# A change to a kernel

A Trainium2 kernel in raw Bass for eight cores. Each change is traced through the code before it is run; then its result is given, and at the end why.

## The inputs

From the reference program:

~~~python
D_MODEL = 1024
BATCH = 32
SEQ = 256
DEPTH = 2
DEC_BATCH = 2
DEC_SEQ = 4096
PAST_LEN = 256
GRID_W = 64
N_MIXERS = 2
N_ATTN_LAYERS = (DEPTH + N_MIXERS - 1) // N_MIXERS
N_CONV_LAYERS = DEPTH // N_MIXERS
HEAD_DIM = 64
N_HEADS = D_MODEL // HEAD_DIM
N_KV_HEADS = 4
GROUP = N_HEADS // N_KV_HEADS
WINDOW = 128
BLOCK = 128
ROPE_THETA = 10000.0
CONV_WIDTH = 31
CONV_PAD = (CONV_WIDTH - 1) // 2
D_FF = 4 * D_MODEL
N_MOD = 6
DN_ALPHA = (2.0 * DEPTH) ** 0.25
DN_BETA = (8.0 * DEPTH) ** -0.25
LN_EPS = 1e-5
NEG_INF = -1e30
ATTN_SCALE = HEAD_DIM ** -0.5
def setup_inputs(seed: int = 0) -> dict:
    key = jax.random.key(seed)
    ks = jax.random.split(key, 32)
    f32 = jnp.float32
    D = D_MODEL
    nrm = lambda k, shape, s: jax.random.normal(k, shape, f32) * s
    w_q_k = nrm(ks[0], (N_ATTN_LAYERS, D, (N_HEADS + N_KV_HEADS) * HEAD_DIM), D ** -0.5)
    w_v = nrm(ks[1], (N_ATTN_LAYERS, D, N_KV_HEADS * HEAD_DIM), DN_BETA * D ** -0.5)
    return {
        "x_prompt": nrm(ks[2], (BATCH, SEQ, D), 1.0),
        "x_sample": nrm(ks[3], (DEC_BATCH, DEC_SEQ, D), 1.0),
        "cache_k": nrm(ks[4], (DEC_BATCH, N_ATTN_LAYERS, PAST_LEN, N_KV_HEADS, HEAD_DIM), 1.0),
        "cache_v": nrm(ks[5], (DEC_BATCH, N_ATTN_LAYERS, PAST_LEN, N_KV_HEADS, HEAD_DIM), DN_BETA),
        "c": nrm(ks[6], (DEC_BATCH, D), 1.0),
        "c_ctx": nrm(ks[7], (D,), 1.0),
        "ada_w": nrm(ks[8], (DEPTH, D, N_MOD * D), 0.5 * D ** -0.5),
        "ada_b": nrm(ks[9], (DEPTH, N_MOD * D), 0.02),
        "attn_w_qkv": jnp.concatenate([w_q_k, w_v], axis=-1),
        "attn_w_o": nrm(ks[10], (N_ATTN_LAYERS, D, D), DN_BETA * D ** -0.5),
        "attn_sink": nrm(ks[11], (N_ATTN_LAYERS, N_HEADS), 0.5),
        "conv_pw1_w": nrm(ks[12], (N_CONV_LAYERS, D, 2 * D), D ** -0.5),
        "conv_pw1_b": nrm(ks[13], (N_CONV_LAYERS, 2 * D), 0.02),
        "conv_dw_w": nrm(ks[14], (N_CONV_LAYERS, CONV_WIDTH, D), CONV_WIDTH ** -0.5),
        "conv_dw_b": nrm(ks[15], (N_CONV_LAYERS, D), 0.02),
        "conv_norm_g": 1.0 + nrm(ks[16], (N_CONV_LAYERS, D), 0.02),
        "conv_norm_b": nrm(ks[17], (N_CONV_LAYERS, D), 0.02),
        "conv_pw2_w": nrm(ks[18], (N_CONV_LAYERS, D, D), DN_BETA * D ** -0.5),
        "conv_pw2_b": nrm(ks[19], (N_CONV_LAYERS, D), 0.02),
        "ln1_g": 1.0 + nrm(ks[20], (DEPTH, D), 0.02),
        "ln1_b": nrm(ks[21], (DEPTH, D), 0.02),
        "mlp_w1": nrm(ks[22], (DEPTH, D, D_FF), D ** -0.5),
        "mlp_b1": nrm(ks[23], (DEPTH, D_FF), 0.02),
        "mlp_w2": nrm(ks[24], (DEPTH, D_FF, D), DN_BETA * D_FF ** -0.5),
        "mlp_b2": nrm(ks[25], (DEPTH, D), 0.02),
        "ln2_g": 1.0 + nrm(ks[26], (DEPTH, D), 0.02),
        "ln2_b": nrm(ks[27], (DEPTH, D), 0.02),
    }
~~~

## The kernel

This version passes the check below. Parts that the changes do not touch are left out, as marked.

~~~python
import numpy as np
import concourse.bass as bass
import concourse.mybir as mybir
from concourse.bass_utils import run_bass_kernel_spmd
F32 = mybir.dt.float32
BF16 = mybir.dt.bfloat16
AF = mybir.ActivationFunctionType
ALU = mybir.AluOpType
DTSZ = {F32: 4, BF16: 2}
D = 1024
ALPHA = 4.0 ** 0.25
EPS = 1e-5
SCALE = 0.125
VEC_SPECS = [("ada_b0", 48), ("ada_b1", 48), ("ln1_g0", 8), ("ln1_b0", 8), ("ln2_g0", 8), ("ln2_b0", 8),
             ("ln1_g1", 8), ("ln1_b1", 8), ("ln2_g1", 8), ("ln2_b1", 8), ("b1_0", 32), ("b1_1", 32),
             ("b2_0", 8), ("b2_1", 8), ("pw1_b", 16), ("dw_b", 8), ("cn_g", 8), ("cn_b", 8),
             ("pw2_b", 8), ("es", 8), ("valid", 2)]
VOFF = {}
_o = 0
for _n, _c in VEC_SPECS:
    VOFF[_n] = _o
    _o += _c
NVEC = _o
PIECES = ([f"ada{l}_{j}{h}" for l in range(2) for j in range(6) for h in "ab"] + ["kv", "wqa", "wqb", "woa", "wob"] +
          [f"w{i}_{l}_{f}{h}" for l in range(2) for i in (1, 2) for f in range(4) for h in "ab"] +
          ["pvala", "pvalb", "pgatea", "pgateb", "dg0", "dg1", "pw2a", "pw2b"])
PIDX = {n: i for i, n in enumerate(PIECES)}
class Signal:
    def __init__(self, nc, name, known):
        self.name, self.sem, self.known = name, nc.alloc_semaphore(name), known
        self.count, self.values = 0, {}
    def on(self, event, by=1):
        assert event not in self.values, (self.name, event)
        self.count += by
        self.values[event] = self.count
        return self.sem, by
    def at(self, event):
        return self.known[event] if self.known is not None else 1
class After:
    def __init__(self, engine):
        self.engine, self.passed = engine, {}
    def wait_ge(self, signal, event):
        value = signal.at(event)
        if self.passed.get(signal.name, 0) < value:
            self.passed[signal.name] = value
            self.engine.wait_ge(signal.sem, value)
class Banks:
    def __init__(self, known):
        self.freed, self.known, self.values = [()] * 8, known, {}
    def fill(self, pe_after, bank, group, *freed_by):
        for signal, event in self.freed[bank]:
            pe_after.wait_ge(signal, event)
        assert group not in self.values, group
        self.freed[bank] = freed_by
        self.values[group] = bank
        return bank
    def of(self, group):
        return self.known[group] if self.known is not None else 0
TILES = [[(0, 512), (512, 512)], [(0, 352), (352, 352), (704, 352)]]
OWN0 = [0, 16]
OWN = [[(0, 512), (512, 512)], [(16, 512), (528, 512)]]
NTOK = [1024, 1056]
SEGS = [[(s * 256, 256, s * 286 + 15) for s in range(4)], [(0, 1056, 0)]]
UCOLS = [4 * 286, 1056]
QBLOCKS = [(1, 0, 16, 112)] + [(n + 2, 16 + n * 128, 128, 0) for n in range(8)] + [(10, 1040, 16, 0)]
SWAP16 = [(i + 16) % 32 for i in range(32)]
def tiles(s, stage):
    if (s, stage) == (1, "mlp1"):
        return OWN[1] + [(528, 256), (784, 256)]
    return (OWN if stage in ("pw2", "mlp1") else TILES)[s]
def whole(t):
    return min(t, 1)
def attn_units(s):
    out = []
    if s == 0:
        for jp in range(2):
            for b in range(8):
                out.append((len(out), jp, [("blk", b // 2 * 2), ("blk", b // 2 * 2 + 1)], b * 128, 128, [None, None], 0))
    else:
        for jp in range(2):
            for (e, qcol, nqw, mq0) in QBLOCKS:
                masks = [2 if e == 2 else 0, 3 if e == 9 else 1, None, None, None]
                out.append((len(out), jp, [("blk", e - 1), ("blk", e + 1), ("blk", e), ("ctx", 0), ("ctx", 1)], qcol, nqw, masks, mq0))
    return out
UNITS = [attn_units(0), attn_units(1)]
KEYS = [[(u[0], i) for u in UNITS[s] for i in range(len(u[2]))] for s in range(2)]
PT_SLOTS = 4
TAP_PARTS = [range(6 * i, 6 * i + 6 if i < 4 else 31) for i in range(5)]
def glu_parts(s, a0, tw):
    out, x0 = [], a0
    while x0 < a0 + tw:
        for (c0, ln, u0) in SEGS[s]:
            if c0 <= x0 < c0 + ln:
                e = min(a0 + tw, c0 + ln)
                out.append((x0, e - x0, u0 + x0 - c0))
                x0 = e
                break
    return out
def hids(s, l, f, t, h):
    return [("hid", s, l, f, t, m) for m in range(4 * h, 4 * h + 4)]
def lins(s, stage, f, t, h):
    return [("lin", s, stage, f, t, m) for m in range(4 * h, 4 * h + 4)]
def linear(s, stage):
    return [x for t in range(len(tiles(s, stage))) for h in range(2) for x in lins(s, stage, 0, t, h)]
def mlp(s, l):
    nt = len((TILES, OWN)[l][s])
    blocks = []
    for f in range(4):
        by_tile = [(t, h) for t in range(nt) for h in range(2)]
        by_half = [(t, h) for h in range(2) for t in range(nt)]
        o = [x for t, h in (by_tile if f == 0 else by_half) for x in hids(s, l, f, t, h)]
        if (s, l, f) == (0, 0, 0):
            blocks.append([x for t in range(2) for y in (hids, lins) for h in range(2) for x in (y(s, l, f, t, h) if y is hids else y(s, "mlp0", f, t, h))])
            continue
        o += [x for t, h in (by_tile if f == 3 else by_half) for x in lins(s, f"mlp{l}", f, t, h)]
        if (s, l, f) == (1, 1, 3):
            o = [x for t, parts in ((0, (0,)), (1, (2, 3))) for y in ([x for h in range(2) for x in hids(s, l, f, t, h)], [x for p in parts for h in range(2) for x in lins(s, "mlp1", f, p, h)]) for x in y]
        blocks.append(o)
    return blocks
def glu(s):
    return [("glu", s, t, m) for h in range(2) for t in range(len(TILES[s])) for m in range(4 * h, 4 * h + 4)]
def attn(s, first, per):
    plan = []
    for k, (u, i) in enumerate(KEYS[s]):
        behind = max(3.5 - 0.5 * i, 2) if s == 1 else 2
        at = first + (k + behind) * per
        plan.append((first + k * per, ("sc", s, k)))
        plan.append((at + 0.01, ("pv", s, k)))
        if i == len(UNITS[s][u][2]) - 1:
            plan += [(at + 0.01, ("den", s, u)), (at + 1.02 * per, ("rec", s, u)), (at + 1.7 * per, ("ao", s, u))]
    return plan
def norm(key, first, r1, r2, lag=2):
    plan = [(first + c * r1, ("sq", key, c)) for c in range(8)]
    plan += [(first + c * r1 + lag, ("st", key, c)) for c in range(8)]
    end = first + 7 * r1 + lag
    plan += [(end + 1, ("var", key)), (end + 2, ("rstd", key))]
    plan += [x for p in range(4) for x in ((end + 3 + p * 2 * r2, ("nsub", key, p)), (end + 3 + p * 2 * r2 + 0.9 * r2, ("nrm", key, p)))]
    plan += [(end + 3 + c // 2 * 2 * r2 + 2.2 + c % 2 * 0.9 * r2, ("use", key, c)) for c in range(8)]
    if key[1] in ("wo", "mlp0", "pw2"):
        plan += [(end + 3 + p * 2 * r2 + 3.6, ("res", key, p)) for p in range(4)]
    return plan
def merge(main, *plans):
    todo = sorted((x for p in plans for x in p), key=lambda x: x[0])
    out, i = [], 0
    for n, step in enumerate(main):
        while i < len(todo) and todo[i][0] <= n:
            out.append(todo[i][1])
            i += 1
        out.append(step)
    return out + [x for _, x in todo[i:]]
def after(main, step):
    return main.index(step) + 1
def conv_part(s, work, lead, gap, span, start):
    main, plan, at = [], [], 0
    def other(n):
        nonlocal at
        main.extend(work[at:at + n])
        at += n
# ... lines 159 to 162 left out
        for g in range(2):
            for part in range(len(TAP_PARTS)):
                main.append(("tap", s, o, g, part))
                other(gap)
            other(2)
        main.append(("sec", "D"))
        plan += norm((s, "cn", o), start + len(main) + 1, 1, 1.2 if s == 0 else 1)
        other(span)
    return main, plan, work[at:]
def schedule():
    o = [("sec", "A")]
    o += [("ada", 0, j, h) for j in range(2) for h in range(2)] + [("coef0", 0), ("coef0", 1)]
    for t in range(2):
        o += [("prep0", 0, t)] + [("k", 0, t, m) for m in range(2)] + [("v", 0, b) for b in range(4 * t, 4 * t + 4)]
    for h in range(2):
        o += [("q", 0, t, m) for t in range(2) for m in range(4 * h, 4 * h + 4)] + [("prep0", 1, h)]
    o += [("prep0", 1, 2), ("preph",)]
    main = [("rk", t, m) for t in range(3) for m in range(2)]
    main += [("rk", "halo", m) for m in range(2)] + [("v", 1, b) for b in (0, 1, 10, 11, 2, 3, 4, 5, 6, 7, 8, 9)]
    main += [("rq", t, m) for h in range(2) for t in range(3) for m in range(4 * h, 4 * h + 4)]
    adas = [(x, ("ada", 0, 2 + i // 2, i % 2)) for i, x in enumerate([8, 12.5, 17, 21.5, 26, 30.5, 36, 60])]
    o += [("sec", "B")] + merge(main, attn(0, 1, 1.1), adas, [(39.2, ("masks",))])
    o += [("gate0", 0), ("gate0", 1), ("coef", 1, 0), ("coef", 1, 1)]
    b0 = mlp(0, 0)
    main = linear(0, "wo") + [("idle",)] * 5 + b0[0] + b0[1] + b0[2]
    plans = [norm((0, "wo", 0), 2, 1, 0.6), norm((0, "wo", 1), 15, 1, 0.7, 3.2)]
    plans += [attn(1, 2, 1.0), [(34, ("sec", "C2"))]]
    plans += [[(54 + 4 * i, ("ada", 1, i // 2, i % 2)) for i in range(6)] + [(80, ("coef", 2, 0)), (80, ("coef", 2, 1))]]
    o += [("sec", "C")] + merge(main, *plans)
    c0, b1 = mlp(1, 0), mlp(0, 1)
    main = linear(1, "wo") + b0[3] + c0[0]
    plans = [norm((1, "wo", t), after(main, ("lin", 1, "wo", 0, t, 0)) + 1, 1, 1) for t in range(3)]
    x = after(main, ("lin", 0, "mlp0", 3, 0, 0)) + 1
    plans += [norm((0, "mlp0", 0), x, 1, 1.3), norm((0, "mlp0", 1), x + 11, 1, 1.3)]
    x = after(main, ("hid", 1, 0, 0, 0, 0))
    plans += [[(x + 4 * i, ("ada", 1, 3 + i // 2, i % 2)) for i in range(6)] + [(x + 30, ("coef", 3, 0)), (x + 30, ("coef", 3, 1))]]
    main += glu(0)
    part, plan, rest = conv_part(0, c0[1] + c0[2] + c0[3], 12, 2, 23, len(main))
    main += part
    main += linear(0, "pw2")
    plans += [plan] + [norm((0, "pw2", t), after(main, ("lin", 0, "pw2", 0, t, 7)) + 1 + 6 * t, 1, 1.3) for t in range(2)]
    main += rest
    x = after(main, ("lin", 1, "mlp0", 3, 0, 7)) + 1
# ... lines 206 to 209 left out
    main += part
    main += linear(1, "pw2")
    plans += [plan] + [norm((1, "pw2", t), after(main, ("lin", 1, "pw2", 0, t, 7)) + 1 + 6 * t, 1, 1) for t in range(2)]
    main += rest
# ... lines 214 to 219 left out
def pieces_of(step):
    kind = step[0]
    if kind == "ada":
        return [f"ada{step[1]}_{step[2]}{'ab'[step[3]]}"]
    if kind in ("k", "v", "rk"):
        return ["kv"]
    if kind in ("q", "rq"):
        return ["wq" + "ab"[step[-1] // 4]]
    if kind == "hid":
        _, s, l, f, t, m = step
        return [f"w1_{l}_{f}{'ab'[m // 4]}.{s}"]
    if kind == "lin":
        _, s, stage, f, t, m = step
# ... lines 233 to 239 left out
SLOTS = 5
HOLD = {"ada0_2a": ("preph",), "ada0_2b": ("preph",)}
def place_pieces(steps):
    order, last = [], {}
    for n, step in enumerate(steps):
# ... lines 245 to 248 left out
    free, slot, before, loads = [(-1, i, None) for i in range(SLOTS)], {}, {}, {}
# ... lines 250 to 258 left out
    for n, step in enumerate(steps):
# ... lines 260 to 262 left out
STEPS, SLOT, BEFORE, LAST_USE = place_pieces(schedule())
TAPS = [[n for n, x in enumerate(STEPS) if x[:2] == ("tap", s)] for s in range(2)]
IN_PARTS = {x[1] for n, x in enumerate(STEPS) if x[0] == "load" and any(taps[0] - 12 <= n <= taps[-1] for taps in TAPS)}
def build_program(known=None):
    nc = bass.Bass("TRN2", target_bir_lowering=False)
    dI = lambda n, s: nc.dram_tensor(n, s, F32, kind="ExternalInput").ap()
    dO = lambda n, s: nc.dram_tensor(n, s, F32, kind="ExternalOutput").ap()
    W = dI("W", [len(PIECES), 128, 8, 512])
# ... lines 271 to 284 left out
    def sb(name, shape, dtype):
        return nc.alloc_sbuf_tensor(name, [128] + shape, dtype).ap()
    VEC = sb("VEC", [NVEC], F32)
    MODS = sb("MODS", [2, 48, 2], F32)
    COEF = sb("COEF", [4, 2, 5, 8], F32)
    CTMP = sb("CTMP", [8], F32)
    EPSC = sb("EPSC", [2], F32)
    CIN = sb("CIN", [8, 2], F32)
    SILUC = sb("SILUC", [8, 32], BF16)
    MEANW = sb("MEANW", [128], BF16)
    ONES = sb("ONES", [64], BF16)
    ADAT = sb("ADAT", [4, 32], F32)
    RING = [sb(f"RING{i}", [8, 512], BF16) for i in range(SLOTS)]
    RP = sb("RP", [2, 8, 512], F32)
    H = [sb("HP", [8, 1024], BF16), sb("HS", [8, 1056], BF16)]
    RS_BYTES, X_BYTES = 8 * 1056 * 4, 64 * 1024
    ARENA = sb("ARENA", [(RS_BYTES + X_BYTES) // 4], F32)
    ps = nc.alloc_psum_tensor("ps", [128, 8, 512], F32).ap()
    def view(at, shape, dtype):
        cnt = int(np.prod(shape))
        assert at % 4 == 0 and at + cnt * DTSZ[dtype] <= RS_BYTES + X_BYTES, at
        ap = ARENA[:, at // 4:(at + cnt * DTSZ[dtype] + 3) // 4]
        if dtype != F32:
            ap = ap.bitcast(dtype)[:, 0:cnt]
        if len(shape) > 1:
            names = " ".join(f"d{i}" for i in range(len(shape)))
            ap = ap.rearrange(f"p ({names}) -> p {names}", **{f"d{i}": n for i, n in enumerate(shape)})
        return ap
    RS = view(0, [8, 1056], F32)
    XT = view(0, [3, 8, 352], F32)
    X0 = RS_BYTES
    Q = [view(X0 + 32768, [8, 1024], BF16), view(0, [8, 1056], BF16)]
    KT = [view(X0 + 24576, [2, 1024], BF16), view(16896, [2, 1536], BF16)]
    VA = [view(X0 + 28672, [8, 4, 64], BF16), view(23040, [12, 2, 192], BF16)]
    KC, VC = view(X0 + 64256, [2, 256], BF16), view(32256, [2, 2, 192], BF16)
    XH = view(X0, [8, 512], F32)
    PT = view(X0, [PT_SLOTS, 1024], BF16)
    DEN = view(X0 + 8192, [2, 512], F32)
    RT = [[view(X0 + 12288 + i * 2048, [512], F32) for i in range(2)], [view(X0 + 62848, [352], F32), view(X0 + 61440, [352], F32)]]
    HT = [view(X0 + 12288 + i * 2048, [512], F32) for i in range(3)]
    UP = [view(X0, [8, UCOLS[s]], BF16) for s in range(2)]
    HH = view(X0 + 16384, [8, 512], BF16)
    KOUT = RING[SLOT["ada0_2a"]].rearrange("p c n -> p (c n)").bitcast(F32).rearrange("p (m n) -> p m n", m=2)
    VOUT = RING[SLOT["ada0_2b"]].rearrange("p c n -> p (c n)").bitcast(F32).rearrange("p (b n) -> p b n", b=8)
    ROPE = view(X0 + 49152, [2, 1536], F32)
    ACC = view(X0 + 49152, [8, 512], F32)
    ZB = [view(X0 + 18432 + i * 1024, [512], BF16) for i in range(4)]
    ZQ = [view(X0 + 22528 + i * 1024, [512], BF16) for i in range(4)]
    SG = [view(X0 + 18432 + i * 2048, [512], F32) for i in range(2)]
    RSTD = [view(X0 + 26624 + i * 2048, [512], F32) for i in range(2)]
    MASKS = view(X0 + 47616, [4, 128], BF16)
    HID = [view(X0 + 30720, [8, NTOK[s]], BF16) for s in range(2)]
    def vcol(name, i=0):
        o = VOFF[name] + i
        return VEC[:, o:o + 1]
    def vrange(name, n):
        return VEC[:, VOFF[name]:VOFF[name] + n]
    def cf(sub, cond, k, c):
        return COEF[:, sub, cond, k, c:c + 1]
    def res(s, c, a0, tw):
        return RP[:, a0 // 512, c, 0:tw] if s == 0 else RS[:, c, a0:a0 + tw]
    def z_of(key, c):
        s, stage, t = key
        if stage == "cn":
            return ACC[:, c, :]
        a0, tw = tiles(s, stage)[t]
        return res(s, c, a0, tw)
    def width(key):
        return 512 if key[1] == "cn" else tiles(key[0], key[1])[key[2]][1]
    NEXT = {"wo": ("mlp0", 1), "mlp0": ("pw1", 2), "pw2": ("mlp1", 3)}
    KEY_ORDER = [x[1] for x in STEPS if x[0] == "sq" and x[2] == 0]
    KEY_NO = {key: n for n, key in enumerate(KEY_ORDER)}
    CHUNKS = [(x[1], x[2]) for x in STEPS if x[0] == "sq"]
    CHUNK_NO = {x: n for n, x in enumerate(CHUNKS)}
    PAIRS = [(x[1], x[2] // 2) for x in STEPS if x[0] == "sq" and x[2] % 2 == 1]
    PAIR_NO = {x: n for n, x in enumerate(PAIRS)}
    SC_ORDER = [(x[1], x[2]) for x in STEPS if x[0] == "sc"]
    SC_NO = {x: n for n, x in enumerate(SC_ORDER)}
    DEN_ORDER = [(x[1], x[2]) for x in STEPS if x[0] == "den"]
    HT_ORDER = [x for x in STEPS if x[0] == "hid" and x[1:3] == (0, 0)]
    HT_NO = {x: n for n, x in enumerate(HT_ORDER)}
    GLUS = [x for x in STEPS if x[0] == "glu"]
    GLU_NO = {x: n for n, x in enumerate(GLUS)}
    ADAS = [x for x in STEPS if x[0] == "ada"]
    ROPES = [x for x in STEPS if x[0] in ("rk", "rq")]
    ROPE_BUF = {x: 0 if x[1] == "halo" else n % 2 for n, x in enumerate(ROPES)}
    ROPE_PREV = {x: next((y for y in reversed(ROPES[:n]) if ROPE_BUF[y] == ROPE_BUF[x]), None) for n, x in enumerate(ROPES)}
    made = {}
    def signal(name):
        made[name] = Signal(nc, name, known[0][name] if known else None)
        return made[name]
    vec_in, cond_in, mask_in, rope_in = signal("vec_in"), signal("cond_in"), signal("mask_in"), signal("rope_in")
    w_in = [signal(f"w_in{i}") for i in range(SLOTS)]
    xp_in, xs_in = [signal(f"xp_in{t}") for t in range(2)], [signal(f"xs_in{t}") for t in range(3)]
    xr_in, xh_in, kc_in, vc_in = signal("xr_in"), signal("xh_in"), signal("kc_in"), signal("vc_in")
    k_out, v_out = signal("k_out"), signal("v_out")
    y_out = [signal(f"y_out{i}") for i in range(2)]
    const_set, silu_set, es_set = signal("const_set"), signal("silu_set"), signal("es_set")
    ada_mm, mods_set, coef_set = signal("ada_mm"), signal("mods_set"), signal("coef_set")
    prep_h, prep_r = signal("prep_h"), signal("prep_r")
    ada_turned = signal("ada_turned")
    k_mm, v_mm, q_mm, rope_mm = signal("k_mm"), signal("v_mm"), signal("q_mm"), signal("rope_mm")
    k_set, v_set, q_set = signal("k_set"), signal("v_set"), signal("q_set")
    k_copy, v_copy = signal("k_copy"), signal("v_copy")
    rope_a, rope_b, rope_sin, rope_set = signal("rope_a"), signal("rope_b"), signal("rope_sin"), signal("rope_set")
    sc_mm, exp_set, masked, pv_mm = signal("sc_mm"), signal("exp_set"), signal("masked"), signal("pv_mm")
    den_a, den_set, den_ln, rec_set, ao_a, ao_set = signal("den_a"), signal("den_set"), signal("den_ln"), signal("rec_set"), signal("ao_a"), signal("ao_set")
    lin_mm, acc_set = signal("lin_mm"), signal("acc_set")
    hid_mm, relu_set, hid_a, hid_d = signal("hid_mm"), signal("relu_set"), signal("hid_a"), signal("hid_d")
    ln_sq, ln_cp, ln_mm, ln_msq, ln_var = signal("ln_sq"), signal("ln_cp"), signal("ln_mm"), signal("ln_msq"), signal("ln_var")
    ln_lg, ln_rstd, ln_sub, ln_out = signal("ln_lg"), signal("ln_rstd"), signal("ln_sub"), signal("ln_out")
    gate_mm, val_mm, gate_set, up_set, up_zero = signal("gate_mm"), signal("val_mm"), signal("gate_set"), signal("up_set"), signal("up_zero")
    tap_mm, conv_set, swish_set, fin_set = signal("tap_mm"), signal("conv_set"), signal("swish_set"), signal("fin_set")
    banks = Banks(known[1] if known else None)
    DONE = {"ada": ada_mm, "k": k_mm, "v": v_mm, "q": q_mm, "rk": rope_mm, "rq": rope_mm, "lin": lin_mm, "hid": hid_mm,
            "glu": val_mm, "tap": tap_mm}
    def square_by_dve(step):
        _, s, l, f, t, m = step
        return s == 0 and l == 0
    def hid_ready(step):
        return (hid_d if square_by_dve(step) else hid_a), step
    def pe_program(pe):
        q = After(pe)
        n = {"lin": 0, "st": 0, "po": 0}
        pool = {"A": {"lin": list(range(8)), "po": [], "st": []},
                "B": {"lin": [4, 5], "po": [(2, 3), (6, 7)], "st": []},
                "C": {"lin": [4, 5], "po": [(2, 3)], "st": [(6, 7)]},
                "C2": {"lin": [4, 5], "po": [(2, 3), (6, 7)], "st": []},
                "T": {"lin": [4, 5], "po": [], "st": [(6, 7)]},
                "D": {"lin": [0, 1, 2, 3], "po": [], "st": [(4, 5), (6, 7)]}}
        section = pool["A"]
        def bank(kind):
            n[kind] += 1
            return section[kind][n[kind] % len(section[kind])]
        def weights(p):
            q.wait_ge(w_in[SLOT[p]], p)
            return RING[SLOT[p]]
        for step in STEPS:
            kind = step[0]
            if kind == "sec":
                section = pool[step[1]]
            elif kind == "ada":
                _, l, j, h = step
# ... lines 428 to 434 left out
                i.then_inc(*ada_mm.on(step))
            elif kind == "k" and step[3] == 0:
                _, s, t, m = step
                a0, tw = TILES[0][t]
                slot = weights("kv")
                keys = [("k", 0, t, m) for m in range(2)]
                vals = [("v", 0, blk) for blk in range(4 * t, 4 * t + 4)]
                kb = [banks.fill(q, bank("lin"), x, (k_set, x), (k_copy, x)) for x in keys]
                vb = [banks.fill(q, bank("lin"), x, (v_set, x), (v_copy, x)) for x in vals]
                for kc in range(8):
                    q.wait_ge(prep_h, (0, "qkv", t, kc))
# ... lines 446 to 454 left out
            elif kind == "v" and step[1] == 1:
# ... lines 456 to 458 left out
                if blk in (0, 1, 10, 11):
                    q.wait_ge(prep_h, ("halo", 7))
                    src, c0 = HH, (0, 128, 256, 384)[(0, 1, 10, 11).index(blk)]
                else:
# ... lines 463 to 467 left out
            elif kind == "q":
# ... lines 469 to 475 left out
                i.then_inc(*q_mm.on(step))
            elif kind in ("rk", "rq"):
                _, t, m = step
                slot = weights(pieces_of(step)[0])
                b = banks.fill(q, bank("lin"), step, (rope_b, step))
                src, (a0, tw) = (HH, (0, 512)) if t == "halo" else (H[1], TILES[1][t])
                for kc in range(8):
                    q.wait_ge(prep_h, ("halo", kc) if t == "halo" else (1, "qkv", t, kc))
                    i = pe.matmul(ps[:, b, 0:tw], slot[:, kc, m % 4 * 128:(m % 4 + 1) * 128], src[:, kc, a0:a0 + tw], start=kc == 0, stop=kc == 7)
                i.then_inc(*rope_mm.on(step))
            elif kind == "sc":
                _, s, k = step
                u, i = KEYS[s][k]
                _, jp, keys, qcol, nqw, masks, mq0 = UNITS[s][u]
                blk, e = keys[i]
                if s == 0:
                    q.wait_ge(k_set, ("k", 0, 1, 1))
# ... lines 493 to 496 left out
                for b in range(2):
                    banks.fill(q, b, step + (b,), (exp_set, step))
                for half in range(2):
                    rows = slice(64 * half, 64 * half + 64)
                    k_ap = KC[rows, jp, e * 128:(e + 1) * 128] if blk == "ctx" else KT[s][rows, jp, e * 128:(e + 1) * 128]
                    mm = pe.matmul(ps[:, half, 0:4 * nqw], k_ap, Q[s][rows, 4 * jp:4 * jp + 4, qcol:qcol + nqw], start=True, stop=True)
                mm.then_inc(*sc_mm.on(step))
            elif kind == "pv":
                _, s, k = step
                u, i = KEYS[s][k]
                _, jp, keys, qcol, nqw, masks, mq0 = UNITS[s][u]
                blk, e = keys[i]
                if i == 0:
                    pair = bank("po")
                    for half in range(2):
                        banks.fill(q, pair[half], (("po", "pd")[half], s, u), (ao_set, (s, u)))
                if s == 0:
                    q.wait_ge(v_set, ("v", 0, 7))
                else:
                    q.wait_ge(v_set, ("v", 1, 9))
                    q.wait_ge(vc_in, "vc")
                    q.wait_ge(const_set, "va_ones")
                if masks[i] is None:
                    q.wait_ge(exp_set, ("sc", s, k))
                else:
                    q.wait_ge(masked, ("sc", s, k))
                p_ap = PT[:, SC_NO[(s, k)] % PT_SLOTS, 0:8 * nqw].rearrange("p (j n) -> p j n", j=2)
                first, end = i == 0, i == len(keys) - 1
                if s == 0:
                    for half in range(2):
                        pe.matmul(ps[64 * half:64 * half + 64, pair[0], 0:4 * nqw], VA[0][:, e, 2 * jp + half, :], p_ap[:, half, :], start=first, stop=end)
                    for half in range(2):
                        mm = pe.matmul(ps[64 * half:64 * half + 64, pair[1], 0:4 * nqw], ONES, p_ap[:, half, :], start=first, stop=end)
                else:
                    for half in range(2):
                        mm = pe.matmul(ps[:, pair[half], 0:4 * nqw], (VC if blk == "ctx" else VA[1])[:, e, jp, 64 * half:64 * half + 128], p_ap[:, half, :], start=first, stop=end)
                mm.then_inc(*pv_mm.on(step))
            elif kind == "lin":
                _, s, stage, f, t, m = step
# ... lines 536 to 540 left out
                for kc in range(8):
                    if stage == "wo":
                        q.wait_ge(ao_set, (s, len(UNITS[s]) - 1))
                    elif stage == "pw2":
                        q.wait_ge(swish_set, (s, t, kc))
                    else:
                        q.wait_ge(*hid_ready(("hid", s, int(stage[3]), f, whole(t) if stage == "mlp1" else t, kc)))
                    i = pe.matmul(ps[:, b, 0:tw], slot[:, kc, m % 4 * 128:(m % 4 + 1) * 128], src[:, kc, c0:c0 + tw], start=kc == 0, stop=kc == 7)
                i.then_inc(*lin_mm.on(step))
            elif kind == "hid":
                _, s, l, f, t, m = step
                a0, tw = tiles(s, f"mlp{l}")[t]
# ... lines 553 to 599 left out
    def act_program(act):
        q = After(act)
        q.wait_ge(cond_in, "c")
        act.activation(SILUC.rearrange("p c (a k) -> p c a k", k=2), CIN.unsqueeze(2).to_broadcast([128, 8, 16, 2]), AF.Silu).then_inc(*silu_set.on("silu"))
        q.wait_ge(vec_in, "vec")
        act.activation(vrange("es", 8), vrange("es", 8), AF.Exp).then_inc(*es_set.on("es"))
        q.wait_ge(const_set, "meanw")
        for step in STEPS:
# ... lines 608 to 615 left out
            elif kind == "preph":
                q.wait_ge(xh_in, "x")
                for c in range(8):
                    act.activation(HH[:, c, :], XH[:, c, :], AF.Identity, bias=cf(0, 1, 1, c), scale=cf(0, 1, 0, c)).then_inc(*prep_h.on(("halo", c)))
            elif kind == "k":
                _, s, t, m = step
# ... lines 622 to 624 left out
            elif kind == "v":
                _, s, blk = step
                q.wait_ge(v_mm, step)
                if s == 0:
                    act.activation(VA[0][:, blk, :, :], ps[:, banks.of(step), 0:256].rearrange("p (j d) -> p j d", j=4), AF.Copy).then_inc(*v_set.on(step))
                else:
                    va = VA[1][:, blk, :, :].rearrange("p a (b d) -> p a b d", b=3)[:, :, 0:3:2, :]
                    act.activation(va, ps[:, banks.of(step), 0:256].rearrange("p (a b d) -> p a b d", a=2, b=2), AF.Copy).then_inc(*v_set.on(step))
            elif kind == "sc":
                _, s, k = step
# ... lines 635 to 637 left out
                if no == 0:
                    q.wait_ge(prep_h, ("halo", 7))
                if no >= PT_SLOTS:
                    q.wait_ge(pv_mm, ("pv",) + SC_ORDER[no - PT_SLOTS])
                act.activation(PT[:, no % PT_SLOTS, 0:8 * nqw].rearrange("p (j n) -> p j n", j=2), ps[:, 0:2, 0:4 * nqw], AF.Exp, scale=SCALE).then_inc(*exp_set.on(step))
            elif kind == "rec":
                _, s, u = step
# ... lines 645 to 649 left out
            elif kind == "hid":
# ... lines 651 to 655 left out
                if square_by_dve(step):
                    no = HT_NO[step]
                    if no >= 3:
                        q.wait_ge(hid_d, HT_ORDER[no - 3])
                    else:
                        q.wait_ge(rope_set, ROPES[-1])
# ... lines 662 to 681 left out
            elif kind == "rstd":
                key = step[1]
                rstd = RSTD[KEY_NO[key] % 2][:, 0:width(key)]
                q.wait_ge(ln_var, key)
                act.activation(rstd, rstd, AF.Ln, bias=EPSC[:, 1:2] if key[1] == "wo" else EPSC[:, 0:1]).then_inc(*ln_lg.on(key))
                q.wait_ge(ln_lg, key)
                act.activation(rstd, rstd, AF.Exp, scale=-0.5).then_inc(*ln_rstd.on(key))
# ... lines 689 to 713 left out
    def z_written(key, c):
        s, stage, t = key
        if stage == "cn":
            return conv_set, (s, t, c)
        return acc_set, ("lin", s, stage, 3 if stage[:3] == "mlp" else 0, t, c)
    def dve_program(dve):
# ... lines 720 to 726 left out
        for step in STEPS:
            kind = step[0]
            if kind == "ada":
# ... lines 730 to 735 left out
                q.wait_ge(ada_turned, step)
                dve.tensor_tensor(MODS[:, l, o:o + 4, :], ADAT[:, :, 0:2], VEC[:, c:c + 4].unsqueeze(2).to_broadcast([128, 4, 2]), ALU.add).then_inc(*mods_set.on(step))
            elif kind == "coef0":
                cond = step[1]
                q.wait_ge(mods_set, ("ada", 0, 1, 1))
                dve.tensor_scalar(COEF[:, 0, cond, 0, :], MODS[:, 0, 8:16, cond], 1.0, None, ALU.add).then_inc(*coef_set.on(step + (0,)))
                dve.tensor_copy(COEF[:, 0, cond, 1, :], MODS[:, 0, 0:8, cond]).then_inc(*coef_set.on(step))
            elif kind == "gate0":
                cond = step[1]
                q.wait_ge(mods_set, ("ada", 0, 2, 1))
                dve.tensor_scalar(COEF[:, 0, cond, 4, :], MODS[:, 0, 16:24, cond], 1.0 / ALPHA, None, ALU.mult).then_inc(*coef_set.on(step))
            elif kind == "coef":
                _, sub, cond = step
                l, j0 = sub // 2, sub % 2 * 3
                g, b, bias = {1: ("ln1_g0", "ln1_b0", "b2_0"), 2: ("ln2_g0", "ln2_b0", "pw2_b"), 3: ("ln1_g1", "ln1_b1", "b2_1")}[sub]
                C = lambda k: COEF[:, sub, cond, k, :]
# ... lines 752 to 755 left out
                coef_last.append(step)
                dve.tensor_scalar(CTMP, mod(1), 1.0, None, ALU.add).then_inc(*coef_set.on(step + (0,)))
                dve.tensor_scalar(C(2), vrange(g, 8), ALPHA, None, ALU.mult).then_inc(*coef_set.on(step + (1,)))
                dve.tensor_tensor(C(3), mod(2), vrange(bias, 8), ALU.mult).then_inc(*coef_set.on(step + (2,)))
                dve.tensor_copy(C(4), mod(2)).then_inc(*coef_set.on(step + (3,)))
                q.wait_ge(coef_set, step + (0,))
                dve.tensor_tensor(C(0), CTMP, vrange(g, 8), ALU.mult).then_inc(*coef_set.on(step + (4,)))
                dve.tensor_tensor(C(1), CTMP, vrange(b, 8), ALU.mult).then_inc(*coef_set.on(step + (5,)))
                q.wait_ge(coef_set, step + (2,))
                dve.scalar_tensor_tensor(C(3), vrange(b, 8), ALPHA, C(3), ALU.mult, ALU.add).then_inc(*coef_set.on(step + (6,)))
                q.wait_ge(coef_set, step + (5,))
                dve.tensor_tensor(C(1), C(1), mod(0), ALU.add).then_inc(*coef_set.on(step))
            elif kind == "k":
# ... lines 769 to 771 left out
                dve.tensor_copy(KOUT[:, m, a0:a0 + tw], ps[:, banks.of(step), 0:tw]).then_inc(*k_copy.on(step))
            elif kind == "v" and step[1] == 0:
                q.wait_ge(v_set, step)
                dve.tensor_copy(VOUT[:, step[2], :], ps[:, banks.of(step), 0:256]).then_inc(*v_copy.on(step))
            elif kind == "q":
# ... lines 777 to 780 left out
            elif kind == "preph":
                q.wait_ge(prep_h, (1, "qkv", 2, 7))
                dve.memset(VA[1][:, :, :, 64:128], 1.0).then_inc(*const_set.on("va_ones"))
            elif kind in ("rk", "rq"):
                _, t, m = step
                b, rt = banks.of(step), RT[ROPE_BUF[step]]
                q.wait_ge(rope_mm, step)
                q.wait_ge(rope_in, "rope")
                q.wait_ge(prep_h, ("halo", 7))
                if ROPE_PREV[step] is not None:
                    q.wait_ge(rope_set, ROPE_PREV[step])
                if t == "halo":
                    cos = ROPE[:, 0, :].rearrange("p (a n) -> p a n", n=256)[:, 0:6:5, :]
                    src, t1, t2 = (x.rearrange("p (a n) -> p a n", n=256) for x in (ps[:, b, 0:512], rt[0], rt[1]))
                else:
                    a0, tw = TILES[1][t]
                    cos = ROPE[:, 0, 240 + a0:240 + a0 + tw]
                    src, t1, t2 = ps[:, b, 0:tw], rt[0][:, 0:tw], rt[1][:, 0:tw]
                dve.tensor_tensor(t1, src, cos, ALU.mult).then_inc(*rope_a.on(step))
                dve.stream_shuffle(t2, src, SWAP16).then_inc(*rope_b.on(step))
            elif kind == "sc":
                _, s, k = step
                u, i = KEYS[s][k]
                _, jp, keys, qcol, nqw, masks, mq0 = UNITS[s][u]
                if masks[i] is not None:
                    p_ap = PT[:, SC_NO[(s, k)] % PT_SLOTS, 0:8 * nqw].rearrange("p (g q) -> p g q", g=8)
                    q.wait_ge(mask_in, "masks")
                    q.wait_ge(exp_set, step)
                    dve.tensor_tensor(p_ap, p_ap, MASKS[:, masks[i], mq0:mq0 + nqw].unsqueeze(1).to_broadcast([128, 8, nqw]), ALU.mult).then_inc(*masked.on(step))
            elif kind == "den":
                _, s, u = step
                _, jp, keys, qcol, nqw, masks, mq0 = UNITS[s][u]
                o = VOFF["es"] + 4 * jp
                q.wait_ge(pv_mm, ("pv", s, KEYS[s].index((u, len(keys) - 1))))
                q.wait_ge(es_set, "es")
                no = DEN_ORDER.index((s, u))
                if no > 1:
                    q.wait_ge(ao_set, DEN_ORDER[no - 2])
                if s == 0:
                    dve.tensor_tensor(DEN[:, u % 2, 0:4 * nqw].rearrange("p (g q) -> p g q", g=4), ps[:, banks.of(("pd", s, u)), 0:4 * nqw].rearrange("p (g q) -> p g q", g=4),
                                      VEC[:, o:o + 4].unsqueeze(2).to_broadcast([128, 4, nqw]), ALU.add).then_inc(*den_set.on((s, u)))
                else:
                    for half, bank in enumerate(("po", "pd")):
                        rows, sums = slice(64 * half, 64 * half + 64), slice(64 - 64 * half, 128 - 64 * half)
                        i = dve.tensor_tensor(DEN[rows, u % 2, 0:4 * nqw].rearrange("p (g q) -> p g q", g=4), ps[sums, banks.of((bank, s, u)), 0:4 * nqw].rearrange("p (g q) -> p g q", g=4),
                                              VEC[rows, o:o + 4].unsqueeze(2).to_broadcast([64, 4, nqw]), ALU.add)
                        i.then_inc(*(den_set if half else den_a).on((s, u)))
            elif kind == "ao":
                _, s, u = step
                _, jp, keys, qcol, nqw, masks, mq0 = UNITS[s][u]
                q.wait_ge(rec_set, (s, u))
                if s == 0:
                    dve.tensor_tensor(H[s][:, 4 * jp:4 * jp + 4, qcol:qcol + nqw], ps[:, banks.of(("po", s, u)), 0:4 * nqw].rearrange("p (g q) -> p g q", g=4),
                                      DEN[:, u % 2, 0:4 * nqw].rearrange("p (g q) -> p g q", g=4), ALU.mult).then_inc(*ao_set.on((s, u)))
                else:
                    for half, bank in enumerate(("po", "pd")):
                        rows = slice(64 * half, 64 * half + 64)
                        i = dve.tensor_tensor(H[s][rows, 4 * jp:4 * jp + 4, qcol:qcol + nqw], ps[rows, banks.of((bank, s, u)), 0:4 * nqw].rearrange("p (g q) -> p g q", g=4),
                                              DEN[rows, u % 2, 0:4 * nqw].rearrange("p (g q) -> p g q", g=4), ALU.mult)
                        i.then_inc(*(ao_set if half else ao_a).on((s, u)))
            elif kind == "hid" and square_by_dve(step):
                _, s, l, f, t, m = step
                a0, tw = TILES[0][t]
                b = banks.of(step)
                q.wait_ge(relu_set, step)
                dve.scalar_tensor_tensor(HID[0][:, m, a0:a0 + tw], ps[:, b, 0:tw], vcol(f"b1_{l}", f * 8 + m), HT[HT_NO[step] % 3][:, 0:tw],
                                         ALU.add, ALU.mult).then_inc(*hid_d.on(step))
            elif kind == "lin":
                _, s, stage, f, t, m = step
# ... lines 850 to 861 left out
                else:
                    q.wait_ge(prep_r, (s, stage, t, m))
                dve.scalar_tensor_tensor(r, ps[:, banks.of(step), 0:tw], cf(sub, s, 4, m), r, ALU.mult, ALU.add).then_inc(*acc_set.on(step))
            elif kind == "var":
                key = step[1]
# ... lines 867 to 877 left out
            elif kind == "nrm":
                _, key, p = step
                rstd = RSTD[KEY_NO[key] % 2][:, 0:width(key)]
                for c in (2 * p, 2 * p + 1):
                    z = z_of(key, c)
                    q.wait_ge(ln_sub, key + (c,))
                    dve.tensor_tensor(z, z, rstd, ALU.mult).then_inc(*ln_out.on(key + (c,)))
            elif kind == "glu":
                _, s, t, m = step
                a0, tw = TILES[s][t]
                if t == 0 and m == 0:
                    if s == 0:
                        q.wait_ge(pv_mm, ("pv", 1, len(KEYS[1]) - 1))
                        q.wait_ge(rope_set, ROPES[-1])
                        q.wait_ge(ao_set, (1, len(UNITS[1]) - 1))
                        q.wait_ge(hid_d, HT_ORDER[-1])
                    else:
                        q.wait_ge(tap_mm, ("tap", 0, 1, 1, 4))
# ... lines 896 to 908 left out
                if s == 1 and t == 2 and m == 7:
                    q.wait_ge(up_set, step)
                    dve.tensor_scalar(UP[1][:, :, 0:16], UP[1][:, :, 0:16], vcol("valid", 0), None, ALU.mult).then_inc(*up_set.on("edge0"))
                    dve.tensor_scalar(UP[1][:, :, 1040:1056], UP[1][:, :, 1040:1056], vcol("valid", 1), None, ALU.mult).then_inc(*up_set.on("edges"))
            elif kind == "tap" and step[4] == 4:
                _, s, o, g, part = step
# ... lines 915 to 919 left out
                for i in range(4):
                    c = g * 4 + i
                    dve.tensor_scalar(ACC[:, c, :], ps[:, banks.of(("tap", s, o, g, i)), 0:512], vcol("dw_b", c), None, ALU.add).then_inc(*conv_set.on((s, o, c)))
    def pool_program(pool):
        q = After(pool)
        for step in STEPS:
            kind = step[0]
            if kind == "load":
# ... lines 928 to 935 left out
                if p in IN_PARTS:
                    for c in range(0, 6, 2):
                        pool.dma_start(out=RING[SLOT[p]][:, c:c + 2, :], in_=src[:, c:c + 2, :]).then_inc(*w_in[SLOT[p]].on((p, c), 16))
                    pool.dma_start(out=RING[SLOT[p]][:, 6:8, :], in_=src[:, 6:8, :]).then_inc(*w_in[SLOT[p]].on(p, 16))
                else:
                    pool.dma_start(out=RING[SLOT[p]], in_=src).then_inc(*w_in[SLOT[p]].on(p, 16))
                if p == "kv":
                    pool.dma_start(out=RP[:, 1, :, :], in_=xP[:, 1, :, :]).then_inc(*xp_in[1].on("x", 16))
            elif step == ("masks",):
                q.wait_ge(pv_mm, ("pv", 0, len(KEYS[0]) - 1))
                pool.dma_start(out=MASKS, in_=masks_d).then_inc(*mask_in.on("masks", 16))
            elif kind == "preph":
                q.wait_ge(prep_h, (1, "qkv", 2, 7))
                pool.dma_start(out=KC, in_=kctx_d).then_inc(*kc_in.on("kc", 16))
                pool.dma_start(out=VC, in_=vctx_d).then_inc(*vc_in.on("vc", 16))
                q.wait_ge(k_copy, ("k", 0, 1, 1))
                pool.dma_start(out=kPo, in_=KOUT).then_inc(*k_out.on("k", 16))
                q.wait_ge(v_copy, ("v", 0, 7))
                pool.dma_start(out=vPo, in_=VOUT).then_inc(*v_out.on("v", 16))
            elif kind in ("rk", "rq"):
                _, t, m = step
                rt = RT[ROPE_BUF[step]]
                if t == "halo":
                    sin = ROPE[:, 1, :].rearrange("p (a n) -> p a n", n=256)[:, 0:6:5, :]
                    t1, t2 = (x.rearrange("p (a n) -> p a n", n=256) for x in rt)
                    dst = KT[1][:, m, :].rearrange("p (a n) -> p a n", n=256)[:, 0:6:5, :]
                else:
                    a0, tw = TILES[1][t]
                    sin, t1, t2 = ROPE[:, 1, 240 + a0:240 + a0 + tw], rt[0][:, 0:tw], rt[1][:, 0:tw]
                    dst = KT[1][:, m, 240 + a0:240 + a0 + tw] if kind == "rk" else Q[1][:, m, a0:a0 + tw]
                q.wait_ge(prep_h, (1, "qkv", 2, 7))
                q.wait_ge(rope_b, step)
                pool.tensor_tensor(t2, t2, sin, ALU.mult).then_inc(*rope_sin.on(step))
                q.wait_ge(rope_sin, step)
                pool.tensor_tensor(dst, t1, t2, ALU.add).then_inc(*rope_set.on(step))
            elif kind == "sq" and step[2] % 2 == 1:
                _, key, c = step
                tw, no = width(key), PAIR_NO[(key, c // 2)]
                q.wait_ge(*z_written(key, c - 1))
                q.wait_ge(*z_written(key, c))
                if no >= 4:
                    before, pair = PAIRS[no - 4]
                    q.wait_ge(ln_mm, before + (2 * pair + 1,))
                pool.tensor_tensor(ZB[no % 4][:, 0:tw], z_of(key, c - 1), z_of(key, c), ALU.add).then_inc(*ln_cp.on(key + (c // 2,)))
            elif kind == "res":
                _, key, p = step
                s, stage, t = key
                stage2, sub = NEXT[stage]
                for c in (2 * p, 2 * p + 1):
                    z = z_of(key, c)
                    q.wait_ge(prep_h, (s, stage2, t, c))
                    pool.tensor_scalar(z, z, cf(sub, s, 2, c), cf(sub, s, 3, c), ALU.mult, ALU.add).then_inc(*prep_r.on((s, stage2, t, c)))
    def sp_program(sp):
        q = After(sp)
# ... lines 990 to 996 left out
        sp.dma_start(out=ROPE, in_=rope_d).then_inc(*rope_in.on("rope", 16))
        q.wait_ge(pv_mm, ("pv", 1, len(KEYS[1]) - 1))
        sp.dma_start(out=RS, in_=xS).then_inc(*xr_in.on("x", 16))
        for s, t in ((0, 0), (0, 1), (1, 0), (1, 2), (1, 3)):
# ... lines 1001 to 1014 left out
def _fm(v):
    v = np.asarray(v, np.float32).reshape(-1, 128)
    return np.ascontiguousarray(v.T)
def _wput(out, name, w):
    for i, h in enumerate("ab"):
        out[PIDX[name + h]] = w[:, i * 512:(i + 1) * 512].reshape(8, 128, 512).transpose(1, 0, 2)
def gather_core(r):
    k = r["kP"].reshape(2, 64, 2, 1024).transpose(3, 2, 0, 1).reshape(4, 256, 4, 64)
    return k, r["vP"].transpose(1, 0, 2).reshape(4, 256, 4, 64)
_NC_CACHE = {}
# ... lines 1025 to 1029 left out
    ada_w, ada_b, wqkv, wo = f(ada_w), f(ada_b), f(attn_w_qkv)[0], f(attn_w_o)[0]
# ... lines 1031 to 1054 left out
    def put(name, arr):
        arr = np.asarray(arr, np.float32)
        vec[:, VOFF[name]:VOFF[name] + arr.shape[1]] = arr
# ... lines 1058 to 1075 left out
    for core in range(8):
        b, s0 = core // 4, (core % 4) * 1024
        xp = x_prompt[4 * core:4 * core + 4].reshape(1024, 8, 128).transpose(2, 1, 0)
        def tok(lo, hi):
            out = np.zeros((hi - lo, 1024), np.float32)
            a, e = max(lo, 0), min(hi, 4096)
            out[a - lo:e - lo] = x_sample[b, a:e]
            return out
# ... lines 1084 to 1116 left out
    for core in range(8):
# ... lines 1118 to 1124 left out
~~~

## The check

Each version is built for the chip and then run in the instruction-level simulator with its race detector on. The run must end, and the outputs must be finite and agree with the reference within bounds. A version can fail by a data race, a semaphore race, a deadlock, NaN or inf, wrong values, a read of memory that it has not written, or a refusal by the build. The simulator fills memory that was never written with NaN and refuses most reads of bytes that still belong to an earlier tile. The race detector takes semaphore waits and drains, with what follows from them, as order. Queue order serves between TensorE's matmuls and transposes, except in the row-tile case below; on another engine it does not order a compute instruction's write after an earlier compute instruction's read, whatever the distance. It also counts as data races, when nothing orders them, two engines on one PSUM bank and 32-partition quadrant, reads included; two matmuls from different row tiles of one tiling mode into one bank and quadrant; and two Pool instructions in which different Q7 cores both read or both write the same 16 partitions, the cores being counted from each operand's start partition. A wait on an engine's compute instruction covers its earlier compute instructions. Most reads of SBUF or PSUM bytes last written under another tensor's name are refused, padding included.

## Change 1, to the kernel above

~~~diff
--- before.py
+++ after.py
@@ -178,13 +178,13 @@
         o += [("q", 0, t, m) for t in range(2) for m in range(4 * h, 4 * h + 4)] + [("prep0", 1, h)]
     o += [("prep0", 1, 2), ("preph",)]
     main = [("rk", t, m) for t in range(3) for m in range(2)]
-    main += [("rk", "halo", m) for m in range(2)] + [("v", 1, b) for b in (0, 1, 10, 11, 2, 3, 4, 5, 6, 7, 8, 9)]
+    main += [("rk", "halo", m) for m in range(2)] + [("v", 1, b) for b in (0, 1, 2, 3, 4, 5, 6)]
     main += [("rq", t, m) for h in range(2) for t in range(3) for m in range(4 * h, 4 * h + 4)]
     adas = [(x, ("ada", 0, 2 + i // 2, i % 2)) for i, x in enumerate([8, 12.5, 17, 21.5, 26, 30.5, 36, 60])]
     o += [("sec", "B")] + merge(main, attn(0, 1, 1.1), adas, [(39.2, ("masks",))])
     o += [("gate0", 0), ("gate0", 1), ("coef", 1, 0), ("coef", 1, 1)]
     b0 = mlp(0, 0)
-    main = linear(0, "wo") + [("idle",)] * 5 + b0[0] + b0[1] + b0[2]
+    main = linear(0, "wo") + [("v", 1, b) for b in (7, 8, 9, 10, 11)] + b0[0] + b0[1] + b0[2]
     plans = [norm((0, "wo", 0), 2, 1, 0.6), norm((0, "wo", 1), 15, 1, 0.7, 3.2)]
     plans += [attn(1, 2, 1.0), [(34, ("sec", "C2"))]]
     plans += [[(54 + 4 * i, ("ada", 1, i // 2, i % 2)) for i in range(6)] + [(80, ("coef", 2, 0)), (80, ("coef", 2, 1))]]
@@ -361,7 +361,7 @@
     SC_ORDER = [(x[1], x[2]) for x in STEPS if x[0] == "sc"]
     SC_NO = {x: n for n, x in enumerate(SC_ORDER)}
     DEN_ORDER = [(x[1], x[2]) for x in STEPS if x[0] == "den"]
-    HT_ORDER = [x for x in STEPS if x[0] == "hid" and x[1:3] == (0, 0)]
+    HT_ORDER = [x for x in STEPS if x[0] == "hid" and x[1:3] == (0, 0) and x[3] > 0]
     HT_NO = {x: n for n, x in enumerate(HT_ORDER)}
     GLUS = [x for x in STEPS if x[0] == "glu"]
     GLU_NO = {x: n for n, x in enumerate(GLUS)}
@@ -400,7 +400,7 @@
             "glu": val_mm, "tap": tap_mm}
     def square_by_dve(step):
         _, s, l, f, t, m = step
-        return s == 0 and l == 0
+        return s == 0 and l == 0 and f > 0
     def hid_ready(step):
         return (hid_d if square_by_dve(step) else hid_a), step
     def pe_program(pe):
@@ -513,8 +513,10 @@
                 if s == 0:
                     q.wait_ge(v_set, ("v", 0, 7))
                 else:
-                    q.wait_ge(v_set, ("v", 1, 9))
-                    q.wait_ge(vc_in, "vc")
+                    if blk == "ctx":
+                        q.wait_ge(vc_in, "vc")
+                    else:
+                        q.wait_ge(v_set, ("v", 1, e))
                     q.wait_ge(const_set, "va_ones")
                 if masks[i] is None:
                     q.wait_ge(exp_set, ("sc", s, k))
@@ -798,15 +800,6 @@
                     src, t1, t2 = ps[:, b, 0:tw], rt[0][:, 0:tw], rt[1][:, 0:tw]
                 dve.tensor_tensor(t1, src, cos, ALU.mult).then_inc(*rope_a.on(step))
                 dve.stream_shuffle(t2, src, SWAP16).then_inc(*rope_b.on(step))
-            elif kind == "sc":
-                _, s, k = step
-                u, i = KEYS[s][k]
-                _, jp, keys, qcol, nqw, masks, mq0 = UNITS[s][u]
-                if masks[i] is not None:
-                    p_ap = PT[:, SC_NO[(s, k)] % PT_SLOTS, 0:8 * nqw].rearrange("p (g q) -> p g q", g=8)
-                    q.wait_ge(mask_in, "masks")
-                    q.wait_ge(exp_set, step)
-                    dve.tensor_tensor(p_ap, p_ap, MASKS[:, masks[i], mq0:mq0 + nqw].unsqueeze(1).to_broadcast([128, 8, nqw]), ALU.mult).then_inc(*masked.on(step))
             elif kind == "den":
                 _, s, u = step
                 _, jp, keys, qcol, nqw, masks, mq0 = UNITS[s][u]
@@ -968,6 +961,15 @@
                 pool.tensor_tensor(t2, t2, sin, ALU.mult).then_inc(*rope_sin.on(step))
                 q.wait_ge(rope_sin, step)
                 pool.tensor_tensor(dst, t1, t2, ALU.add).then_inc(*rope_set.on(step))
+            elif kind == "sc":
+                _, s, k = step
+                u, i = KEYS[s][k]
+                _, jp, keys, qcol, nqw, masks, mq0 = UNITS[s][u]
+                if masks[i] is not None:
+                    p_ap = PT[:, SC_NO[(s, k)] % PT_SLOTS, 0:8 * nqw].rearrange("p (g q) -> p g q", g=8)
+                    q.wait_ge(mask_in, "masks")
+                    q.wait_ge(exp_set, step)
+                    pool.tensor_tensor(p_ap, p_ap, MASKS[:, masks[i], mq0:mq0 + nqw].unsqueeze(1).to_broadcast([128, 8, nqw]), ALU.mult).then_inc(*masked.on(step))
             elif kind == "sq" and step[2] % 2 == 1:
                 _, key, c = step
                 tw, no = width(key), PAIR_NO[(key, c // 2)]
~~~

### Trace

1. The hunks in order.
   - `schedule`, section B: the sample value steps become blocks 0 to 6.
   - `schedule`, section C: the five `("idle",)` steps become `("v", 1, b)` for 7 to 11. These touch `VA[1]`, `HH`, `H[1]`, the `kv` ring slot, banks 4 and 5, and `v_set`.
   - `HT_ORDER` keeps only f > 0, and `square_by_dve` gains `f > 0`. These touch `HT`, `HID[0]`, `hid_a` and `hid_d`.
   - The PE "pv" waits become per block: `vc_in` for "ctx", otherwise `v_set` of block `e`.
   - The mask multiply leaves DVE and goes to Pool. It touches `PT`, `MASKS`, `mask_in`, `exp_set` and `masked`.

2. First question: can a "pv" now wait for a "v" that PE issues later?
   - Section C's main list is 16 `wo` steps (n = 0..15), then v 7..11 at n = 16..20.
   - `attn(1, 2, 1.0)` places sc k at 2 + k and pv k at 2 + k + max(3.5 − 0.5i, 2) + 0.01.
   - Unit 0 has e = 1 and uses blocks 0, 2, 1, all done in section B.
   - Block 7 is first used by e = 6, i = 1, k = 26: 28 + 3 = 31.01, after n = 16.
   - Block 11 is first used by e = 10, i = 1, k = 46: 48 + 3 = 51.01, after n = 20.
   - Each needed value step precedes its pv on PE, and ACT copies them in STEPS order, so `v_set` values rise in block order. No cycle arises here.

3. Removed waits: `v_set ("v",1,9)` covered every block, because 9 was last in the old order. The new wait names the exact block read by `VA[1][:, e, jp, ...]`. The "ctx" keys read `VC`, guarded by `vc_in`, and the `const_set` wait stays for both. This closes.

4. Mask multiply on Pool: `PT`, `MASKS` and the output are all SBUF, so the Trainium skill's ban on GpSimd touching PSUM is not met.
   - The op waits `mask_in` and `exp_set`, and PE waits `masked` before reading the slot.
   - ACT reuses a slot only after `pv_mm` of four keys earlier, and that pv waited on `masked`.
   - Operands start at partition 0, so each Q7 core keeps its own 16 partitions.
   - The mask DMA is issued from Pool at 39.2 of section B, before any s = 1 score step. This closes.

5. Square of f = 0 moved to ACT: `hid_ready` switches to `hid_a` through the same predicate, so PE's wait follows the producer. `HT_NO` is looked up only where `square_by_dve` holds, so the dropped f = 0 entries are not asked for. `HT_ORDER[-1]` is still f = 3, so the `glu` wait keeps its meaning. Part of ACT's `hid` branch is left out and is not guessed at.

6. The late value steps and their source. For blocks 0, 1, 10 and 11, PE executes `q.wait_ge(prep_h, ("halo", 7))` and `src, c0 = HH, (0, 128, 256, 384)[...]`. Block 10 reads HH columns 256..383 and block 11 reads 384..511, over eight chunks.
   - `HH = view(X0 + 16384, [8, 512], BF16)` is bytes X0+16384 to X0+24576, chunk c at 16384 + 1024c.
   - `ZB` is X0 + 18432 + 1024i for i 0..3, exactly HH chunks 2 to 5.
   - `ZQ` is X0 + 22528 onward; its first two slots are HH chunks 6 and 7.
   - So the norm scratch lies on the halo. In the old order, v 10 and 11 ran in section B, before any `wo` product, so a `ZB` write waiting on `acc_set` of a `wo` step also followed those PE reads.

7. Does any norm write `ZB` before v 10 at n = 19 and v 11 at n = 20?
   - `norm((0,"wo",0), 2, 1, 0.6)` puts sq c at 2 + c: pairs at 3, 5, 7, 9, filling ZB[0..3]. The st steps are at 4..11, all before n = 19.
   - `norm((0,"wo",1), 15, 1, 0.7, 3.2)` puts sq c at 15 + c: pairs at 16, 18, 20, 22, PAIR_NO 4..7, again ZB[0..3]. Its st steps are at 18.2 + c.
   - So HH chunks 2..5 have been claimed by Pool once, and are being claimed a second time, around the late reads.

8. Is the second claim ordered against v 10? Take pair 5, (0,"wo",1) c = 2, 3, written to ZB[1] at X0+19456, which is HH chunk 3, full 1024 bytes.
   - Pool waits `z_written` for c = 2 and 3: `acc_set` of `lin` steps at n = 10 and 11.
   - It waits `ln_mm` of PAIRS[1], the (0,"wo",0) c = 3 statistic at time 7.
   - Both depend on PE instructions before v 10, so neither puts the write after v 10's read of chunk 3.

9. Is the write instead ordered before the read, through something PE waits on?
   - PE's statistic for that pair is at 20.2 and 21.2, after v 11 in the list.
   - `masked` now comes from Pool and covers earlier Pool work. The sq of pair 5 is at 18. The first mask behind it is sc k = 16, also at 18, whose pv falls at 18 + 3.01 = 21.01, after v 11.
   - pv k = 15 is at 20.51, also after v 11. The last masked pv before v 10 is k = 11 at 16.01, whose mask was at 13.
   - The score fills wait `exp_set` from ACT, whose printed waits there are `prep_h` and `pv_mm`.
   - No printed chain orders the pair 5 write and the v 10 or v 11 read of chunk 3 in either direction. It is a Pool write against a PE read on the same bytes.

10. Could values fail first? The (0,"wo",0) writes precede v 10 in time, so `VA[1]` blocks 10 and 11 would be built from layer-norm sums, finite but wrong. All views belong to `ARENA`, so the other-name refusal does not apply. The race comes on the way, while the run is in section C; a comparison comes only after the end.

11. Remaining places, briefly. Banks 4 and 5 in section C are freed through `v_set`, so v 7..11 have their evacuation wait. The longer hold on the `kv` slot passes through `place_pieces`, whose lines are partly left out, so it is not judged.

12. Forecast: the leading fault is the unordered access on HH/ZB chunk 3 between v 10 or v 11 on PE and Pool's pair 5 sum. Wrong blocks 10 and 11 stand behind it. A data race is expected first.

Verdict before the run: it fails with a data race (chance of passing: 3 in 100).

### Result

The version failed with a data race.

~~~text
RaceCondition: Single-core race (core 0)
READ(ARENA) without proper synchronization with prior op WRITE(ARENA) which is Pool instruction #106, but this READ is only synchronized with Pool instructions through #104.
Prior Instruction I-19337 :  PL TensorTensor out=[dt.bfloat16@ARENA_set+26112:[[49664, 128], [1, 512]]] in=[dt.float32@RP_set+4096:[[8192, 128], [1, 512]], dt.float32@RP_set+4608:[[8192, 128], [1, 512]]] op=AluOpType.add  update:S[ln_cp]++1
Current Instruction I-1652 :  PE Matmult out=[dt.float32@ps_set+2560:[[4096, 128], [1, 256]]] in=[dt.bfloat16@RING4_set+1280:[[4096, 128], [1, 256]], dt.bfloat16@ARENA_set+26368:[[49664, 128], [1, 128]]] start_tensor_calc=False stop_tensor_calc=False tile_size=(128, 128) tile_position=(0, 0) 
~~~

## Trying a fix

Steps 6 to 8 found this fault. Pool #106 sums RP[:, 1] chunks 0 and 1 into ZB[0] at X0+18432: PAIR_NO 4, one before step 8's pair 5. The PE read at X0+18944 is block 10, HH chunk 2. Blocks 10 and 11 must stay in section B.

~~~diff
--- before.py
+++ after.py
@@ -179,5 +179,5 @@
     o += [("prep0", 1, 2), ("preph",)]
     main = [("rk", t, m) for t in range(3) for m in range(2)]
-    main += [("rk", "halo", m) for m in range(2)] + [("v", 1, b) for b in (0, 1, 2, 3, 4, 5, 6)]
+    main += [("rk", "halo", m) for m in range(2)] + [("v", 1, b) for b in (0, 1, 10, 11, 2, 3, 4)]
     main += [("rq", t, m) for h in range(2) for t in range(3) for m in range(4 * h, 4 * h + 4)]
     adas = [(x, ("ada", 0, 2 + i // 2, i % 2)) for i, x in enumerate([8, 12.5, 17, 21.5, 26, 30.5, 36, 60])]
@@ -185,5 +185,5 @@
     o += [("gate0", 0), ("gate0", 1), ("coef", 1, 0), ("coef", 1, 1)]
     b0 = mlp(0, 0)
-    main = linear(0, "wo") + [("v", 1, b) for b in (7, 8, 9, 10, 11)] + b0[0] + b0[1] + b0[2]
+    main = linear(0, "wo") + [("v", 1, b) for b in (5, 6, 7, 8, 9)] + b0[0] + b0[1] + b0[2]
     plans = [norm((0, "wo", 0), 2, 1, 0.6), norm((0, "wo", 1), 15, 1, 0.7, 3.2)]
     plans += [attn(1, 2, 1.0), [(34, ("sec", "C2"))]]
~~~

All HH reads precede the wo products again, so the acc_set waits order ZB and ZQ writes after them. Five value steps remain in section C. Block 5 comes at 16 and is first needed at 21.01. Its likely columns, 400 to 527 of H[1], are overwritten only by unit 4's ao, after its pv_mm. The f = 0 squares on ACT rest on left-out lines and are the main risk of a hidden second fault. Chance of passing: 77 in 100.

The patched version passed the check.

The run confirms the cause and the whole patch; the patched version was not run on a chip. It cures the fault and keeps five value steps in section C, giving up only late 10 and 11. "overwritten only by unit 4's ao" is false: unit 4 writes chunks 0 to 3, and unit 14 later writes chunks 4 to 7. The columns and the `ZQ` order rest on left-out lines.

## Why change 1 failed

The deciding rule is that two views of one arena hold the same bytes where their byte ranges overlap, and across engines only semaphore waits and drains, with what follows from them, put a write after an earlier read. Before the change every `HH` read stood ahead of the `wo` products, so `acc_set` brought each `ZB` write after it.

A chip would be harmed even without the race: pairs 0 to 3 (times 3 to 9) had already overwritten chunks 2 to 5 (not run).

The trace in hindsight. The forecast of a data race was right. Steps 6 to 9 decided it: the overlap of `HH` and `ZB`, the late `HH` reads and the missing order.

Step 12 is false in "the unordered access on HH/ZB chunk 3" as the leading fault, with "Pool's pair 5 sum": the race reported is on chunk 2, with pair 4 at time 16. Step 9's argument carries over to pair 4 for `masked` and the score fills only: pair 5's statistics come after v 11, but pair 4's first one, at 18.2, comes before v 10. Its waits are among the lines left out, and only the message shows that it gives no order. The cause is the same.

The second fault of step 10, wrong values in blocks 10 and 11, is absent from the patched version, which reads the halo in section B. Step 11 left the `kv` slot hold open on omitted lines; the patched version, whose last value step stands at the same place in section C, raised nothing there.

To carry over. When steps are moved later in a schedule, work out the byte range of each buffer they read and check every view that shares it: a scratch write that was ordered only because the reader came before its producer's matmuls loses that order.
